# A change to a kernel

A Trainium2 kernel in raw Bass. Each change is traced through the code before it is run; then its result is given, and at the end why.

## The inputs

From the reference program:

~~~python
D_MODEL = 1024
BATCH = 1
SEQ = 256
DEPTH = 1
HEAD_DIM = 64
SB_HEADS = 8
SB_WIDTH = SB_HEADS * HEAD_DIM
RG_BLOCKS = 4
RG_BLOCK_DIM = 64
RG_WIDTH = RG_BLOCKS * RG_BLOCK_DIM
CA_HEADS = 4
CA_WIDTH = CA_HEADS * HEAD_DIM
D_MIX = SB_WIDTH + RG_WIDTH + CA_WIDTH
D_IN = 3 * SB_WIDTH + 2 * RG_WIDTH + CA_WIDTH
IN_SPLITS = (SB_WIDTH, 2 * SB_WIDTH, 3 * SB_WIDTH, 3 * SB_WIDTH + RG_WIDTH, 3 * SB_WIDTH + 2 * RG_WIDTH)
MEM_LEN = 256
CONV_WIDTH = 4
LRU_C = 8.0
SB_BLOCK = 128
N_EXPERTS = 64
TOP_K = 8
N_GROUPS = 8
TOPK_GROUPS = 4
D_EXPERT = 256
D_SHARED = 256
ROUTED_SCALE = 2.5
RMS_EPS = 1e-6
kernel_name = 'hybrid_stickbreak_rglru_memxattn_moe'
_drawn_inputs = setup_inputs
def setup_inputs(seed: int = 0) -> dict:
    key = jax.random.key(seed)
    ks = jax.random.split(key, 28)
    f = jnp.float32
    L = DEPTH
    def nrm(k, shape, fan_in):
        return jax.random.normal(k, shape, f) * fan_in ** -0.5
    def gain(k, shape):
        return 1.0 + 0.02 * jax.random.normal(k, shape, f)
    def small(k, shape):
        return 0.02 * jax.random.normal(k, shape, f)
    u = jax.random.uniform(ks[11], (L, RG_WIDTH), f, 0.9, 0.999)
    a0 = u ** (1.0 / LRU_C)
    lru_lambda = jnp.log(a0) - jnp.log1p(-a0)
    return {
        'x': jax.random.normal(ks[0], (BATCH, SEQ, D_MODEL), f),
        'mem': jax.random.normal(ks[1], (BATCH, MEM_LEN, D_MODEL), f),
        'norm_mix_g': gain(ks[2], (L, D_MODEL)),
        'norm_mem_g': gain(ks[3], (L, D_MODEL)),
        'w_in': nrm(ks[4], (L, D_MODEL, D_IN), D_MODEL),
        'conv_w': nrm(ks[5], (L, CONV_WIDTH, RG_WIDTH), CONV_WIDTH),
        'conv_b': small(ks[6], (L, RG_WIDTH)),
        'w_rgate': nrm(ks[7], (L, RG_BLOCKS, RG_BLOCK_DIM, RG_BLOCK_DIM), RG_BLOCK_DIM),
        'b_rgate': small(ks[8], (L, RG_WIDTH)),
        'w_igate': nrm(ks[9], (L, RG_BLOCKS, RG_BLOCK_DIM, RG_BLOCK_DIM), RG_BLOCK_DIM),
        'b_igate': small(ks[10], (L, RG_WIDTH)),
        'lru_lambda': lru_lambda,
        'w_mem_kv': nrm(ks[12], (L, D_MODEL, 2 * CA_WIDTH), D_MODEL),
        'q_norm_g': gain(ks[13], (L, HEAD_DIM)),
        'k_norm_g': gain(ks[14], (L, HEAD_DIM)),
        'g_out_sb': gain(ks[15], (L, SB_WIDTH)),
        'g_out_rg': gain(ks[16], (L, RG_WIDTH)),
        'g_out_ca': gain(ks[17], (L, CA_WIDTH)),
        'w_out': nrm(ks[18], (L, D_MIX, D_MODEL), D_MIX),
        'norm_ffn_g': gain(ks[19], (L, D_MODEL)),
        'w_router': nrm(ks[20], (L, D_MODEL, N_EXPERTS), D_MODEL),
        'router_bias': 0.01 * jax.random.normal(ks[21], (L, N_EXPERTS), f),
        'w_gate_e': nrm(ks[22], (L, N_EXPERTS, D_MODEL, D_EXPERT), D_MODEL),
        'w_up_e': nrm(ks[23], (L, N_EXPERTS, D_MODEL, D_EXPERT), D_MODEL),
        'w_down_e': nrm(ks[24], (L, N_EXPERTS, D_EXPERT, D_MODEL), D_EXPERT),
        'w_gate_sh': nrm(ks[25], (L, D_MODEL, D_SHARED), D_MODEL),
        'w_up_sh': nrm(ks[26], (L, D_MODEL, D_SHARED), D_MODEL),
        'w_down_sh': nrm(ks[27], (L, D_SHARED, D_MODEL), D_SHARED),
    }
def setup_inputs(seed=0):
    import zlib
    import numpy as np
    out = dict(_drawn_inputs(seed))
    spreads = {}
    factors = {'b_rgate': 3.591, 'b_igate': 2.779}
    for name, (base, spread) in spreads.items():
        noise = np.random.default_rng([zlib.crc32(name.encode()), seed]).standard_normal(out[name].shape)
        drawn = base * np.exp(spread * noise) if base else spread * noise
        out[name] = __import__('jax').numpy.asarray(drawn.astype(out[name].dtype))
    for name, factor in factors.items():
        out[name] = (out[name] * factor).astype(out[name].dtype)
    return out
~~~

## The kernel

This version passes the check below. Parts that the changes do not touch are left out, as marked.

~~~python
import concourse.bass as bass
from concourse import mybir
from contextlib import ExitStack
def hybrid_decoder_layer(
    nc: bass.Bass,
    x, mem, norm_mix_g, norm_mem_g, w_in, conv_w, conv_b, w_rgate, b_rgate, w_igate, b_igate, lru_lambda,
    w_mem_kv, q_norm_g, k_norm_g, g_out_sb, g_out_rg, g_out_ca, w_out, norm_ffn_g, w_router, router_bias,
    w_gate_e, w_up_e, w_down_e, w_gate_sh, w_up_sh, w_down_sh, out,
):
    F32, F32R, BF16, I32 = mybir.dt.float32, mybir.dt.float32r, mybir.dt.bfloat16, mybir.dt.int32
    ALU = mybir.AluOpType
    ACT = mybir.ActivationFunctionType
    AX = mybir.AxisListType
    P = 128
    _, SEQ, D = x.shape
    NT = SEQ // P
    KD = D // P
    HD = 64
    SB, RG, CA = 512, 256, 256
    SB_HEADS, CA_HEADS = SB // HD, CA // HD
    NE, GROUPS, DE = w_router.shape[2], 8, w_gate_e.shape[3]
    EG = NE // GROUPS
    KH = DE // P
    SLOTS = 64
    PAIRS = NE // 2
# ... lines 26 to 28 left out
    RING = 4
    WARM_UP = 8
    KB = 1024
    base = (nc.sbuf_base + 31) // 32 * 32
# ... lines 33 to 37 left out
    def at(name, offset, shape, dt=F32):
# ... lines 39 to 49 left out
    ring_gu = [at(f"ring_gu{s}", o_ring + 24 * KB * s, [P, 2, KD, DE]) for s in range(RING)]
    ring_d = [at(f"ring_d{s}", o_ring + 24 * KB * s + 16 * KB, [P, KH, D]) for s in range(RING)]
# ... lines 52 to 85 left out
    yhi = at("yhi", o_R + 16 * KB, [P, D], F32R)
    ylo = at("ylo", o_R + 20 * KB, [P, D], F32R)
# ... lines 88 to 97 left out
    pick = [at(f"pick{b}", o_V + 4 * KB * b, [P, NT, 8 * SLOTS], F32R) for b in range(2)]
# ... lines 99 to 110 left out
    ov_xg = at("ov_xg", o_O + 8 * KB, [P, KD, P])
    g_ffn = at("g_ffn", o_O + 12 * KB + 2080 + 2 * KB, [P, D])
    rt = Space(o_O + 8 * KB)
# ... lines 114 to 118 left out
    rt = Space(o_O + 12 * KB)
    score = rt("score", [P, NT, NE])
    choice = rt("choice", [P, NT, NE])
    rt = Space(o_O + 12 * KB + 2080 + 6 * KB)
    cand = rt("cand", [P, NT, NE])
    repl = rt("repl", [P, NT, NE])
    gatew = rt("gatew", [P, NT, NE])
    rt = Space(o_O + 12 * KB + 2080 + 8 * KB)
    e_h = rt("e_h", [P, KH, P])
    e_sg = rt("e_sg", [P, DE])
# ... lines 129 to 136 stand in the diff
    ones_b = r("ones_b", [P, P], BF16)
    vecs = r("vecs", [42, P])
    vec = r("vec", [P, 42])
    zeros = r("zeros", [P, SEQ])
    iota1 = r("iota1", [P, SEQ + SLOTS])
    wg_r = r("wg_r", [P, 2, HD])
# ... lines 143 to 149 stand in the diff
    lam = r("lam", [P, 8, 2])
    mx = r("mx", [P, 2, 4])
# ... lines 152 to 159 stand in the diff
        ps = ctx.enter_context(nc.psum_tensor("ps", [P, 8, 512], F32))
        U, T, Y, ACC = 0, 1, (2, 3), (4, 5, 6, 7)
        (
            x_loaded, mem_loaded, vec_loaded, wg_loaded, wV_loaded, kv_loaded, wo_loaded, x1_loaded,
            gffn_loaded, rt_loaded, rb_loaded, consts, zeroed, ssq_act, std_act, xn_dve, vec_ps, vec_dve,
# ... lines 165 to 176 stand in the diff
            rt_loaded rb_loaded consts zeroed ssq_act std_act xn_dve vec_ps vec_dve xT_ps xT_act xT_dve
# ... lines 178 to 188 stand in the diff
        wR_loaded = [ctx.enter_context(nc.semaphore(f"wR_loaded{g}")) for g in range(3)]
        gu_loaded = [ctx.enter_context(nc.semaphore(f"gu_loaded{i}")) for i in range(RING)]
        d_loaded = [ctx.enter_context(nc.semaphore(f"d_loaded{i}")) for i in range(RING)]
        block = ctx.enter_context(nc.Block())
        owner = ["act" if n % 2 == 0 else "dve" for n in range(18)]
# ... lines 194 to 214 left out
        def slot(j):
            return (j + 1) % RING
        def fills(it, j):
            return 4 * it + (j + 1) // RING + 1
# ... lines 219 to 223 left out
        def _(sp):
            def cols(c, n):
                return w_in[0][:, c:c + n].rearrange("(k p) n -> p k n", p=P)
            sp.dma_start(x_in[:], x[0].rearrange("(t p) d -> p t d", p=P)).then_inc(x_loaded, 16)
# ... lines 228 to 230 left out
            for v, n in ((norm_mix_g[0], 8), (norm_mem_g[0], 8), (g_out_sb[0], 4), (g_out_rg[0], 2), (g_out_ca[0], 2),
                         (conv_w[0].rearrange("t c -> (t c)"), 8), (conv_b[0], 2), (b_rgate[0], 2), (b_igate[0], 2),
                         (lru_lambda[0], 2)):
                sp.dma_start(vecs[at_row:at_row + n, :], rows(v, n)).then_inc(vec_loaded, 16)
                at_row += n
            for i, v in enumerate((q_norm_g[0], k_norm_g[0])):
                for half in range(2):
                    sp.dma_start(vecs[QN + i:QN + i + 1, half * HD:(half + 1) * HD], rows(v, 1)).then_inc(vec_loaded, 16)
            for g in range(4):
                sp.dma_start(wA[g][:], cols(256 * g, 256)).then_inc(wA_loaded[g], 16)
            sp.dma_start(mem_in[:], mem[0].rearrange("(t p) d -> p t d", p=P)).then_inc(mem_loaded, 16)
            sp.dma_start(wV[:], cols(2 * SB, SB)).then_inc(wV_loaded, 16)
            for g in (2, 0, 1):
                if g == 0:
                    sp.dma_start(w_kv[:], w_mem_kv[0].rearrange("(k p) n -> p k n", p=P)).then_inc(kv_loaded, 16)
                sp.dma_start(wR[g][:], cols(3 * SB + 256 * g, 256)).then_inc(wR_loaded[g], 16)
            sp.wait_ge(unit_ps, 10)
            load_expert(sp, 1, w_gate_e[0, 0], w_up_e[0, 0], w_down_e[0, 0])
            sp.wait_ge(unit_ps, 14)
            sp.dma_start(wo[:], w_out[0].rearrange("(k p) n -> p k n", p=P)).then_inc(wo_loaded, 16)
            sp.wait_ge(o_ps, SB_HEADS)
            load_expert(sp, 0, w_gate_sh[0], w_up_sh[0], w_down_sh[0])
            sp.wait_ge(unit_ps, 20)
            for e in (1, 2):
# ... lines 255 to 266 stand in the diff
                        n = slot(2 * half + side)
                        sp.dma_start(ring_gu[n][:, 0], w_gate_e[0, bass.ds(e, 1)].rearrange("o (p k) n -> p (o k) n", k=KD)).then_inc(gu_loaded[n], 16)
                        sp.dma_start(ring_gu[n][:, 1], w_up_e[0, bass.ds(e, 1)].rearrange("o (p k) n -> p (o k) n", k=KD)).then_inc(gu_loaded[n], 16)
                    sp.wait_ge(y_ps, 2 * p + 2)
# ... lines 271 to 276 stand in the diff
                    sp.wait_ge(out_dve, 2 * t + half + 1)
                    c = slice(half * 512, (half + 1) * 512)
                    sp.dma_start(out[0, t * P:(t + 1) * P, c], x1[:, t, c]).then_inc(stored, 16)
            sp.wait_ge(stored, 16 * 2 * NT)
        @block.gpsimd
        def _(pool):
            chain = [0]
            def link(ins):
                chain[0] += 1
                ins.then_inc(pool_chain, 1)
                pool.wait_ge(pool_chain, chain[0])
            def diagonal(t, value_off, cmp, lo, n):
                return pool.affine_select(out=t, in_=t, compare_op=cmp, fill=value_off, base=lo, pattern=[[-1, n]],
                                          channel_multiplier=1)
            pool.memset(stat[:, 14:15], 0.0).then_inc(consts, 1)
            link(pool.memset(ident[:], 0.0))
            link(pool.memset(zeros[:], 0.0))
            link(pool.memset(ones[:], 1.0))
# ... lines 295 to 301 stand in the diff
            link(pool.iota(iota1[:], pattern=[[1, SEQ + SLOTS]], base=1, channel_multiplier=0,
                           allow_small_or_imprecise_dtypes=True))
            pool.memset(grp[:], HUGE).then_inc(consts, 1)
            pool.wait_ge(memT_ps, 4)
            for b in range(2):
# ... lines 307 to 309 left out
            pool.memset(stat[:, 15:16], 0.0).then_inc(zeroed, 1)
            for kind, h in walk:
# ... lines 312 to 314 left out
                for t, off in ((keep[h % 2], 1.0), (beta[h % 2], 0.0)):
                    for c in (0, 2):
                        last = pool.affine_select(out=t[:, c * P:(c + 1) * P], in_=t[:, c * P:(c + 1) * P],
                                                  compare_op=ALU.is_gt, fill=off, base=0, pattern=[[-1, P]],
                                                  channel_multiplier=1)
# ... lines 320 to 327 left out
            pool.tensor_tensor(y_sq[:, 0, :], y_sq[:, 0, :], y_sq[:, 1, :], ALU.add).then_inc(ysum_pool, 1)
# ... lines 329 to 338 left out
        def _(act):
            chain = [0]
            def link(ins):
                chain[0] += 1
                ins.then_inc(act_chain, 1)
                act.wait_ge(act_chain, chain[0])
# ... lines 345 to 369 left out
            def evac(n):
# ... lines 371 to 385 left out
                else:
                    dst, bias = (rg_r, BR) if n == 20 else (rg_i, BI)
# ... lines 388 to 467 left out
            act.wait_ge(rg_dve, 1)
# ... lines 469 to 484 left out
            for t in range(NT):
                act.wait_ge(rt_ps, t + 1)
                nc.scalar.activation(score[:, t, :], ps[:, 4 + t, 0:NE], ACT.Sigmoid).then_inc(score_act, 1)
                act.wait_ge(s_gu_ps, t + 1)
                nc.scalar.activation(s_sg[:, t, :], ps[:, 6 + t, 0:DE], ACT.Silu).then_inc(s_sg_act, 1)
            for t in range(NT):
                nc.scalar.copy(xhi[:, t], xn2[:, t]).then_inc(split_act, 1)
# ... lines 492 to 520 stand in the diff
                    act.wait_ge(pt_ps, p + 2)
                    nc.scalar.copy(S[j % 2][:], ps[:, T, 0:SEQ]).then_inc(S_act, 1)
                    act.wait_ge(gslot_dve, 2 * p + 2)
                    for half in range(2):
                        act.wait_ge(y_ps, 2 * p + half + 1)
                        nc.scalar.mul(yhi[:, half * 512:(half + 1) * 512], ps[:, Y[half], :],
# ... lines 527 to 536 stand in the diff
            def link(ins):
                chain[0] += 1
                ins.then_inc(dve_chain, 1)
                dve.wait_ge(dve_chain, chain[0])
            def mean_eps(col, n_ssq):
                dve.wait_ge(ssq_act, n_ssq)
                nc.vector.tensor_scalar(stat[:, col + 2:col + 4], stat[:, col:col + 2], 1.0 / D, EPS, ALU.mult,
                                        ALU.add).then_inc(xn_dve, 1)
# ... lines 545 to 578 left out
            def evac(n):
                dve.wait_ge(unit_ps, n + 1)
                b = ps[:, n % 4, :]
                if n < 8:
                    dst, src = qk[:, n, :], b[:, 0:SEQ]
                elif n < 10:
                    dst, src = v_sb[:, n - 8, :], b
                elif n < 12:
                    dst, src = ca_raw[:, 0, n - 10, :], b[:, 0:CA]
                elif n < 14:
                    link(nc.vector.tensor_copy(v_ca[:, n - 12, :], b[:, CA:2 * CA]))
                    dst, src = ca_raw[:, 1, n - 12, :], b[:, 0:CA]
                elif n < 16:
                    dst, src = xpad[:, n - 14, 3:3 + SEQ], b[:, 0:SEQ]
                elif n < 18:
                    dst, src = gate[:, n - 16, :], b[:, 0:SEQ]
# ... lines 595 to 794 left out
            def shared_hidden(t):
                dve.wait_ge(s_sg_act, t + 1)
                nc.vector.tensor_tensor(s_h[:, t].rearrange("q k p -> q p k"), s_sg[:, t, :].rearrange("q (p k) -> q p k", k=KH),
                                        ps[:, 6 + t, DE:2 * DE].rearrange("q (p k) -> q p k", k=KH), ALU.mult).then_inc(s_h_dve, 1)
# ... lines 799 to 807 left out
            def shared_evac(t):
                dve.wait_ge(s_hT_ps, t + 1)
                nc.vector.tensor_copy(s_hT[:, :, t * P:(t + 1) * P],
                                      ps[:, t, 0:KH * P].rearrange("p (k q) -> p k q", k=KH)).then_inc(s_hT_dve, 1)
# ... lines 812 to 816 left out
            dve.wait_ge(count_ps, 1)
            link(nc.vector.scalar_tensor_tensor(posm[:], ps[:, 3, 0:NT * NE].rearrange("p (t e) -> p t e", t=NT), 1.0,
                                                repl[:], ALU.add, ALU.mult))
            def build_pick(o, buf):
                for t in range(NT):
                    nc.vector.tensor_tensor(
                        pick[buf][:, t, :].rearrange("p (e s) -> p e s", s=SLOTS),
                        iota1[:, 0:SLOTS].unsqueeze(1).to_broadcast([P, 8, SLOTS]),
                        posm[:, t, bass.ds(8 * o, 8)].unsqueeze(2).to_broadcast([P, 8, SLOTS]),
# ... lines 826 to 837 stand in the diff
            link(nc.vector.tensor_tensor(gatew[:], repl[:], score[:], ALU.mult))
            link(nc.vector.reduce_sum(stat[:, 4:6], gatew[:], AX.X))
            link(nc.vector.tensor_scalar(stat[:, 4:6], stat[:, 4:6], 1e-20, None, ALU.add))
# ... lines 841 to 892 stand in the diff
            def octets(it, gather_last):
                for j in range(8):
                    p, o, q, ob = 8 * it + j, 2 * it + j // 4, j % 4, j // 4
                    more = ob == 0 or gather_last
                    if q == 0 and more:
                        dve.wait_ge(pt_ps, p + 1)
# ... lines 899 to 905 stand in the diff
                    dve.wait_ge(hT_ps, p + 1)
                    hidden_T(hTs_dve)
                    dve.wait_ge(S_act, p + 2)
                    slot_gates(gslot[:, j % 2:j % 2 + 1], gslot_dve)
                    dve.wait_ge(gslot_dve, 2 * p + 2)
                    for half in range(2):
                        dve.wait_ge(yhi_act, 2 * p + half + 2)
                        c = slice(half * 512, (half + 1) * 512)
                        nc.vector.scalar_tensor_tensor(ylo[:, c], ps[:, Y[half], :], gslot[:, j % 2:j % 2 + 1],
# ... lines 915 to 926 stand in the diff
        def _(pe):
            mm = nc.tensor.matmul
            pe.wait_ge(consts, 2)
            for _ in range(WARM_UP):
                mm(ps[:, 0, 0:SEQ], ident[:], zeros[:], start=True, stop=True)
            pe.wait_ge(vec_loaded, 16 * 14)
            nc.tensor.transpose(ps[:, 3, 0:42], vecs[:], ident[0:42, 0:42]).then_inc(vec_ps, 1)
            def transposes(src, b0, sem):
                for k in range(KD):
# ... lines 936 to 938 left out
                    if k % 2:
                        last.then_inc(sem, 1)
            pe.wait_ge(xn_dve, 3)
            transposes(lambda t, k: xn[:, t, k * P:(k + 1) * P], 4, xT_ps)
            def unit(n):
# ... lines 944 to 983 left out
                elif n < 22:
# ... lines 985 to 987 left out
                    for c in range(2):
                        for half in range(2):
                            rws = slice(half * HD, (half + 1) * HD)
                            last = mm(b[rws, c * SEQ:(c + 1) * SEQ], w[rws, c, :], xc[rws, c, :], start=True, stop=True)
                elif n < 26:
                    h = n - 22
                    rws = slice(h % 2 * HD, (h % 2 + 1) * HD)
# ... lines 995 to 1012 left out
            for kind, n in walk:
# ... lines 1014 to 1018 left out
                elif kind == "z":
# ... lines 1020 to 1026 left out
                    rws = slice(n % 2 * HD, (n % 2 + 1) * HD)
# ... lines 1028 to 1130 left out
            pe.wait_ge(gu_loaded[0], 32)
# ... lines 1132 to 1139 left out
            pe.wait_ge(route_dve, 2)
# ... lines 1141 to 1145 left out
            mm(pb[:, 2 * NE:3 * NE], ones_b[:], picked[:, 1, :], start=False, stop=True).then_inc(count_ps, 1)
            pe.wait_ge(d_loaded[0], 16)
            pe.wait_ge(score_act, 2)
# ... lines 1149 to 1151 left out
            shared_down(1, 0)
            shared_down(1, 1).then_inc(s_down_ps, 1)
            def gather_chunk(k, buf, bank):
                for i, (part, t) in enumerate(((xhi, 0), (xhi, 1), (xlo, 0), (xlo, 1))):
                    last = mm(ps[:, bank, :], part[:, t, k, :], pick[buf][:, t, :], start=i == 0, stop=i == 3)
# ... lines 1157 to 1163 stand in the diff
                gather_chunk(k, 0, Y[k % 2])
            def gate_up(rows_a, rows_b, na, nb, sem, gathered=None):
                for k in range(KD):
                    if gathered is not None:
                        pe.wait_ge(xg_act if k % 2 == 0 else xg_dve, gathered + (k // 2 + 1))
                    for side, (lhs, n) in enumerate(((rows_a, na), (rows_b, nb))):
                        last = mm(ps[side * SLOTS:(side + 1) * SLOTS, U, :], lhs(k), ring_gu[n][:, :, k, :],
                                  start=k == 0, stop=k == KD - 1)
                last.then_inc(sem, 2)
            def hidden_T(h, sem):
                for kk in range(KH):
                    last = nc.tensor.transpose(ps[:, U, kk * P:(kk + 1) * P], h[:, kk, :], ident[:])
                last.then_inc(sem, 1)
            def slots_T(picks, gate_cols, sem):
                for t in range(NT):
                    nc.tensor.transpose(ps[:, T, t * P:(t + 1) * P], picks(t).bitcast(F32), ident[:])
                for t in range(NT):
                    last = mm(ps[:, T, SEQ:SEQ + 4], picks(t), gate_cols(t), start=t == 0, stop=t == NT - 1)
                last.then_inc(sem, 1)
            def down(na, nb, sem):
                for half in range(2):
                    for kk in range(KH):
                        for side, n in enumerate((na, nb)):
                            last = mm(ps[side * SLOTS:(side + 1) * SLOTS, Y[half], :],
                                      e_hT[:, kk, side * SLOTS:(side + 1) * SLOTS],
                                      ring_d[n][:, kk, half * 512:(half + 1) * 512], start=kk == 0, stop=kk == KH - 1)
                    last.then_inc(sem, 1)
            def scatter(to_token, hi, lo, sem=None, final=False):
                for t in range(NT):
                    for half in range(2):
                        for i, y in enumerate((hi, lo)):
                            last = mm(ps[:, ACC[2 * t + half], :], to_token[:, t * P:(t + 1) * P],
                                      y[:, half * 512:(half + 1) * 512], start=False, stop=final and i == 1,
                                      skip_group_check=True)
                        if final:
# ... lines 1199 to 1227 stand in the diff
                    na, nb = slot(2 * j), slot(2 * j + 1)
                    more = ob == 0 or gather_last
                    pe.wait_ge(gu_loaded[na], 32 * fills(it, 2 * j))
                    pe.wait_ge(gu_loaded[nb], 32 * fills(it, 2 * j + 1))
                    pe.wait_ge(hTs_dve, p + 1)
                    c = 2 * q * SLOTS
                    gate_up(lambda k: xg[ob][:, k, c:c + SLOTS], lambda k: xg[ob][:, k, c + SLOTS:c + 2 * SLOTS],
                            na, nb, gu_ps, 4 * o if q == 0 else None)
# ... lines 1236 to 1252 stand in the diff
                        gather_chunk(2 * q, 1 - ob, Y[0])
                        gather_chunk(2 * q + 1, 1 - ob, Y[1])
                    pe.wait_ge(h_dve, p + 1)
# ... lines 1256 to 1262 stand in the diff
                    if more:
                        pe.wait_ge(xg_act, 4 * (o + 1) + q + 1)
# ... lines 1265 to 1279 stand in the diff
def kernel(**inputs):
    import numpy as _np
    import concourse.bacc as _bacc
    from concourse import mybir as _mybir
    from concourse.bass_utils import run_bass_kernel_spmd as _run
# ... lines 1285 to 1294 left out
~~~

## The check

Each version is built for the chip and then run in the instruction-level simulator with its race detector on. The run must end, and the outputs must be finite and agree with the reference within bounds. A version can fail by a data race, a semaphore race, a deadlock, NaN or inf, wrong values, a read of memory that it has not written, or a refusal by the build. The simulator fills memory that was never written with NaN and refuses most reads of bytes that still belong to an earlier tile. The race detector takes semaphore waits and drains, with what follows from them, as order. Queue order serves between TensorE's matmuls and transposes, except in the row-tile case below; on another engine it does not order a compute instruction's write after an earlier compute instruction's read, whatever the distance. It also counts as data races, when nothing orders them, two engines on one PSUM bank and 32-partition quadrant, reads included; two matmuls from different row tiles of one tiling mode into one bank and quadrant; and two Pool instructions in which different Q7 cores both read or both write the same 16 partitions, the cores being counted from each operand's start partition. A wait on an engine's compute instruction covers its earlier compute instructions. Most reads of SBUF or PSUM bytes last written under another tensor's name are refused, padding included.

## Change 1, to the kernel above

~~~diff
--- before.py
+++ after.py
@@ -129,8 +129,6 @@
     e_hT = rt("e_hT", [P, KH, P])
     S = [rt(f"S{b}", [P, SEQ], F32R) for b in range(2)]
     ov_pick = rt("ov_pick", [P, NT, P], F32R)
-    ov_S = rt("ov_S", [P, SEQ], F32R)
-    ov_h = rt("ov_h", [P, KH, P])
     ident = r("ident", [P, P])
     ones = r("ones", [P, P])
     upper = r("upper", [P, P], BF16)
@@ -143,7 +141,8 @@
     wg_i = r("wg_i", [P, 2, HD])
     picked = r("picked", [P, NT, NE], BF16)
     posm = r("posm", [P, NT, NE])
-    gates2 = r("gates2", [P, NT, PAIRS, 4], F32R)
+    gates2 = r("gates2", [P, NT, NE, 2], F32R)
+    pair_gates = gates2[:].rearrange("p t (n two) h -> p t n (two h)", two=2)
     stat = r("stat", [P, 16])
     gslot = r("gslot", [P, 2])
     ov_gslot = r("ov_gslot", [P, 1])
@@ -152,8 +151,14 @@
     ca_rs = r("ca_rs", [P, 2, NT, CA_HEADS])
     g_rs = r("g_rs", [P, 3, NT])
     grp = r("grp", [P, NT, 16])
-    cnt_row = r("cnt_row", [1, 4, NE + 1])
-    cum = r("cum", [1, NE + 1], I32)
+    row = r("row", [P, 1])
+    cnt = r("cnt", [P, NE])
+    blk = r("blk", [P, NE])
+    end = r("end", [P, NE])
+    before = r("before", [P, NE])
+    item = r("item", [P, 4])
+    n_extra = r("n_extra", [P, 1], I32)
+    extra = r("extra", [1, 2 * P], I32)
     assert r.offset <= nc.sbuf_usable_end, r.offset - nc.sbuf_usable_end
     MIX, MEM, GOUT, CW, CB, BR, BI, LAM, QN, KN = 0, 8, 16, 24, 32, 34, 36, 38, 40, 41
     with ExitStack() as ctx:
@@ -165,12 +170,12 @@
             xT_ps, xT_act, xT_dve, memT_ps, memT_act, memT_dve, unit_ps, unit_act, unit_dve, conv_dve, z_ps,
             bc_act, mask_pool, w_dve, wT_ps, wT_act, o_ps, yT_dve, lam_act, lam_dve, gelu_dve, gelu_act,
             rg_act, camax_dve, cap_dve, oca_ps, oca_dve, yrg_dve, ysq_act, wo_ps, x1_dve, x2T_ps, x2T_act,
-            x2T_dve, split_act, split_dve, rt_ps, score_act, route_dve, count_ps, cum_dve, s_gu_ps,
+            x2T_dve, split_act, split_dve, rt_ps, score_act, route_dve, count_ps, cnt_dve, s_gu_ps,
             s_sg_act, s_h_dve, s_hT_ps, s_hT_dve, s_down_ps, pick_dve, gather_ps, xg_act, xg_dve, gu_ps,
             sg_act, h_dve, hT_ps, hTs_dve, pt_ps, S_act, gslot_dve, y_ps, yhi_act, ylo_dve,
             ov_pick_dve, ov_gather_ps, ov_xg_act, ov_xg_dve, ov_pt_ps, ov_S_act, ov_gslot_dve, ov_gu_ps,
-            ov_sg_act, ov_h_dve, ov_hT_ps, ov_hTs_dve, ov_y_ps, ov_yhi_act, ov_ylo_dve, ov_scatter_ps,
-            last_ps, out_dve, stored, act_chain, dve_chain, pool_chain, rg_dve, ca_ss_dve, ca_rt_act,
+            ov_sg_act, ov_h_dve, ov_hT_ps, ov_hTs_dve, ov_y_ps, ov_yhi_act, ov_ylo_dve, item_dve,
+            item_ps, extra_dve, last_ps, out_dve, stored, act_chain, dve_chain, pool_chain, rg_dve, ca_ss_dve, ca_rt_act,
             ca_rs_dve, gates_dve, ahi_act, alo_dve, whi_act, wlo_dve, yg_act, ysum_pool, g_rt_act,
         ) = [ctx.enter_context(nc.semaphore(name)) for name in """
             x_loaded mem_loaded vec_loaded wg_loaded wV_loaded kv_loaded wo_loaded x1_loaded gffn_loaded
@@ -178,11 +183,11 @@
             memT_ps memT_act memT_dve unit_ps unit_act unit_dve conv_dve z_ps bc_act mask_pool w_dve
             wT_ps wT_act o_ps yT_dve lam_act lam_dve gelu_dve gelu_act rg_act camax_dve cap_dve oca_ps
             oca_dve yrg_dve ysq_act wo_ps x1_dve x2T_ps x2T_act x2T_dve split_act split_dve rt_ps
-            score_act route_dve count_ps cum_dve s_gu_ps s_sg_act s_h_dve s_hT_ps s_hT_dve s_down_ps
+            score_act route_dve count_ps cnt_dve s_gu_ps s_sg_act s_h_dve s_hT_ps s_hT_dve s_down_ps
             pick_dve gather_ps xg_act xg_dve gu_ps sg_act h_dve hT_ps hTs_dve pt_ps S_act gslot_dve y_ps
             yhi_act ylo_dve ov_pick_dve ov_gather_ps ov_xg_act ov_xg_dve ov_pt_ps ov_S_act
             ov_gslot_dve ov_gu_ps ov_sg_act ov_h_dve ov_hT_ps ov_hTs_dve ov_y_ps ov_yhi_act ov_ylo_dve
-            ov_scatter_ps last_ps out_dve stored act_chain dve_chain pool_chain rg_dve ca_ss_dve
+            item_dve item_ps extra_dve last_ps out_dve stored act_chain dve_chain pool_chain rg_dve ca_ss_dve
             ca_rt_act ca_rs_dve gates_dve ahi_act alo_dve whi_act wlo_dve yg_act ysum_pool g_rt_act
         """.split()]
         wA_loaded = [ctx.enter_context(nc.semaphore(f"wA_loaded{g}")) for g in range(4)]
@@ -255,12 +260,9 @@
                 load_expert(sp, slot(e), w_gate_e[0, e], w_up_e[0, e], w_down_e[0, e])
             sp.wait_ge(s_down_ps, 1)
             load_expert(sp, slot(3), w_gate_e[0, 3], w_up_e[0, 3], w_down_e[0, 3])
-            sp.wait_ge(cum_dve, 1)
             with sp.Fori(0, (NE - 4) // 4) as i:
                 for half in range(2):
                     p = 2 * i + half
-                    done = nc.sync.value_load(cum[0:1, bass.ds(2 * p + 2, 1)], min_val=0, max_val=NE)
-                    sp.wait_ge(ov_gu_ps, 2 * done + 1)
                     sp.wait_ge(gu_ps, 2 * p + 2)
                     for side in range(2):
                         e = 4 * i + 2 * half + side + 4
@@ -271,6 +273,21 @@
                     for side in range(2):
                         e = 4 * i + 2 * half + side + 4
                         n = slot(2 * half + side)
+                        sp.dma_start(ring_d[n][:], w_down_e[0, bass.ds(e, 1)].rearrange("o (p k) n -> p (o k) n", k=KH)).then_inc(d_loaded[n], 16)
+            sp.wait_ge(extra_dve, 1)
+            n_more = nc.sync.value_load(n_extra[0:1, 0:1], min_val=0, max_val=NE // 4)
+            with nc.sync.If(n_more > 0):
+                sp.wait_ge(gu_ps, 2 * PAIRS - 2)
+                with nc.sync.Fori(0, n_more) as i:
+                    sp.wait_ge(ov_gu_ps, 2 * i + 1)
+                    e0 = nc.sync.value_load(extra[0:1, bass.ds(2 * i, 1)], min_val=0, max_val=NE - 1)
+                    e1 = nc.sync.value_load(extra[0:1, bass.ds(2 * i + 1, 1)], min_val=0, max_val=NE - 1)
+                    for n, e in ((slot(0), e0), (slot(1), e1)):
+                        sp.dma_start(ring_gu[n][:, 0], w_gate_e[0, bass.ds(e, 1)].rearrange("o (p k) n -> p (o k) n", k=KD)).then_inc(gu_loaded[n], 16)
+                        sp.dma_start(ring_gu[n][:, 1], w_up_e[0, bass.ds(e, 1)].rearrange("o (p k) n -> p (o k) n", k=KD)).then_inc(gu_loaded[n], 16)
+                    sp.wait_ge(y_ps, 2 * PAIRS - 2)
+                    sp.wait_ge(ov_y_ps, 2 * i + 1)
+                    for n, e in ((slot(0), e0), (slot(1), e1)):
                         sp.dma_start(ring_d[n][:], w_down_e[0, bass.ds(e, 1)].rearrange("o (p k) n -> p (o k) n", k=KH)).then_inc(d_loaded[n], 16)
             for t in range(NT):
                 for half in range(2):
@@ -295,7 +312,8 @@
             diagonal(ident[:], 1.0, ALU.not_equal, 0, P).then_inc(consts, 1)
             link(pool.memset(ones_b[:], 1.0))
             link(pool.memset(xpad[:, :, 0:3], 0.0))
-            link(pool.memset(cnt_row[:], 0.0))
+            link(pool.memset(before[:], 0.0))
+            link(pool.iota(row[:], pattern=[[0, 1]], base=0, channel_multiplier=1, allow_small_or_imprecise_dtypes=True))
             link(pool.memset(upper[:], 1.0))
             link(pool.affine_select(out=upper[:], in_=upper[:], compare_op=ALU.is_gt, fill=0.0, base=0,
                                     pattern=[[1, P]], channel_multiplier=-1))
@@ -492,29 +510,23 @@
             for i in range(KD // 2):
                 act.wait_ge(gather_ps, 2 * i + 1)
                 nc.scalar.copy(xg[0][:, 2 * i, :], ps[:, Y[0], :]).then_inc(xg_act, 1)
-            def overflow(p):
-                lo = nc.scalar.value_load(cum[0:1, bass.ds(2 * p, 1)], min_val=0, max_val=NE)
-                hi = nc.scalar.value_load(cum[0:1, bass.ds(2 * p + 2, 1)], min_val=0, max_val=NE)
-                with nc.scalar.If(hi > lo):
-                    with nc.scalar.Fori(lo, hi) as j:
-                        act.wait_ge(ov_gather_ps, 2 * j + 1)
-                        nc.scalar.copy(ov_xg[:, 0:4, :], ps[:, Y[0], :].rearrange("p (a b) -> p a b", a=4)).then_inc(ov_xg_act, 1)
-                        act.wait_ge(ov_pt_ps, j + 1)
-                        nc.scalar.copy(ov_S[:], ps[:, T, 0:SEQ]).then_inc(ov_S_act, 1)
-                        act.wait_ge(ov_gu_ps, 2 * j + 3)
-                        act.wait_ge(h_dve, p + 1)
-                        nc.scalar.activation(e_sg[:], ps[:, U, 0:DE], ACT.Silu).then_inc(ov_sg_act, 1)
-                        act.wait_ge(ov_gslot_dve, 2 * j + 2)
-                        for half in range(2):
-                            act.wait_ge(ov_y_ps, 2 * j + half + 1)
-                            nc.scalar.mul(yhi[:, half * 512:(half + 1) * 512], ps[:, Y[half], :],
-                                          ov_gslot[:]).then_inc(ov_yhi_act, 1)
+            def extra_pair(i):
+                act.wait_ge(ov_gather_ps, 2 * i + 1)
+                nc.scalar.copy(ov_xg[:, 0:4, :], ps[:, Y[0], :].rearrange("p (a b) -> p a b", a=4)).then_inc(ov_xg_act, 1)
+                act.wait_ge(ov_pt_ps, i + 1)
+                nc.scalar.copy(S[0][:], ps[:, T, 0:SEQ]).then_inc(ov_S_act, 1)
+                act.wait_ge(ov_gu_ps, 2 * i + 3)
+                nc.scalar.activation(e_sg[:], ps[:, U, 0:DE], ACT.Silu).then_inc(ov_sg_act, 1)
+                act.wait_ge(ov_gslot_dve, 2 * i + 2)
+                for half in range(2):
+                    act.wait_ge(ov_y_ps, 2 * i + half + 2)
+                    nc.scalar.mul(yhi[:, half * 512:(half + 1) * 512], ps[:, Y[half], :],
+                                  ov_gslot[:]).then_inc(ov_yhi_act, 1)
             def octets(it, gather_last):
                 for j in range(8):
                     p, o, q, ob = 8 * it + j, 2 * it + j // 4, j % 4, j // 4
                     act.wait_ge(gu_ps, 2 * p + 2)
                     nc.scalar.activation(e_sg[:], ps[:, U, 0:DE], ACT.Silu).then_inc(sg_act, 1)
-                    overflow(p)
                     if ob == 0 or gather_last:
                         act.wait_ge(gather_ps, 8 * (o + 1) + 2 * q + 1)
                         nc.scalar.copy(xg[1 - ob][:, 2 * q, :], ps[:, Y[0], :]).then_inc(xg_act, 1)
@@ -527,10 +539,14 @@
                                       gslot[:, j % 2:j % 2 + 1]).then_inc(yhi_act, 1)
             act.sem_inc(S_act, 1)
             act.sem_inc(yhi_act, 1)
-            act.wait_ge(cum_dve, 1)
             with act.Fori(0, PAIRS // 8 - 1) as it:
                 octets(it, True)
             octets(PAIRS // 8 - 1, False)
+            act.wait_ge(extra_dve, 1)
+            n_more = nc.scalar.value_load(n_extra[0:1, 0:1], min_val=0, max_val=NE // 4)
+            with nc.scalar.If(n_more > 0):
+                with nc.scalar.Fori(0, n_more) as i:
+                    extra_pair(i)
         @block.vector
         def _(dve):
             chain = [0]
@@ -826,12 +842,7 @@
                         ALU.is_equal).then_inc(pick_dve, 1)
             shared_evac(1)
             build_pick(0, 0)
-            cr = cnt_row
-            link(nc.vector.tensor_scalar(cr[:, 1, 0:NE], ps[0:1, 3, 2 * NE:3 * NE], float(SLOTS), None, ALU.is_gt))
-            link(nc.vector.tensor_scalar(cr[:, 2, 0:NE], ps[0:1, 3, 2 * NE:3 * NE], float(SLOTS + P), None, ALU.is_gt))
-            link(nc.vector.tensor_tensor(cr[:, 1, 0:NE], cr[:, 1, 0:NE], cr[:, 2, 0:NE], ALU.add))
-            link(nc.vector.tensor_tensor_scan(cr[:, 0, 1:NE + 1], cr[:, 1, 0:NE], cr[:, 3, 0:NE], 0.0, ALU.add, ALU.add))
-            nc.vector.tensor_copy(cum[:], cr[:, 0, :]).then_inc(cum_dve, 1)
+            nc.vector.tensor_copy(cnt[:], ps[:, 3, 2 * NE:3 * NE]).then_inc(cnt_dve, 1)
             for t in range(NT):
                 dve.wait_ge(split_act, t + 1)
                 nc.vector.tensor_tensor(xlo[:, t], xn2[:, t], xhi[:, t].bitcast(F32), ALU.subtract).then_inc(split_dve, 1)
@@ -841,52 +852,61 @@
             link(nc.vector.reciprocal(stat[:, 4:6], stat[:, 4:6]))
             for t in range(NT):
                 link(nc.vector.tensor_scalar(gatew[:, t, :], gatew[:, t, :], stat[:, 4 + t:5 + t], 2.5, ALU.mult, ALU.mult))
-            g4 = gatew[:].rearrange("p t (n two) -> p t n two", two=2)
-            link(nc.vector.tensor_copy(gates2[:, :, :, 0:2], g4))
-            nc.vector.tensor_tensor(gates2[:, :, :, 2:4], g4, gates2[:, :, :, 0:2].bitcast(F32),
+            g1 = gatew[:].unsqueeze(3)
+            link(nc.vector.tensor_copy(gates2[:, :, :, 0:1], g1))
+            nc.vector.tensor_tensor(gates2[:, :, :, 1:2], g1, gates2[:, :, :, 0:1].bitcast(F32),
                                     ALU.subtract).then_inc(gates_dve, 1)
             for i in range(KD // 2):
                 dve.wait_ge(gather_ps, 2 * i + 2)
                 nc.vector.tensor_copy(xg[0][:, 2 * i + 1, :], ps[:, Y[1], :]).then_inc(xg_dve, 1)
-            dve.wait_ge(cum_dve, 1)
-            def slot_gates(dst, sem, sides=(0, 1)):
-                for part, side in enumerate(sides):
-                    rws = slice(part * SLOTS, (part + 1) * SLOTS)
-                    nc.vector.reduce_sum(dst[rws], ps[rws, T, SEQ + side:SEQ + side + 3:2], AX.X).then_inc(sem, 1)
+            def list_extra():
+                dve.wait_ge(cnt_dve, 1)
+                link(nc.vector.tensor_scalar(blk[:], cnt[:], float(SLOTS), None, ALU.is_gt))
+                for more in (2, 3):
+                    link(nc.vector.scalar_tensor_tensor(blk[:], cnt[:], float(more * SLOTS), blk[:], ALU.is_gt, ALU.add))
+                link(nc.vector.tensor_tensor_scan(end[:], blk[:], before[:], 0.0, ALU.add, ALU.add))
+                link(nc.vector.tensor_scalar(before[:], end[:], row[:], None, ALU.is_le))
+                link(nc.vector.reduce_sum(item[:, 0:1], before[:], AX.X))
+                link(nc.vector.tensor_tensor(blk[:], blk[:], before[:], ALU.mult))
+                link(nc.vector.reduce_sum(item[:, 1:2], blk[:], AX.X))
+                link(nc.vector.tensor_scalar(item[:, 2:3], item[:, 0:1], float(NE), float(SEQ), ALU.is_ge, ALU.mult))
+                link(nc.vector.tensor_tensor(item[:, 1:2], row[:], item[:, 1:2], ALU.subtract))
+                link(nc.vector.tensor_scalar(item[:, 1:2], item[:, 1:2], float(SLOTS), float(SLOTS), ALU.mult, ALU.add))
+                link(nc.vector.tensor_scalar(item[:, 1:2], item[:, 1:2], float(SEQ), item[:, 2:3], ALU.min, ALU.max))
+                link(nc.vector.tensor_scalar(item[:, 0:1], item[:, 0:1], float(NE - 1), None, ALU.min))
+                nc.vector.tensor_copy(item[:, 3:4], item[:, 1:2]).then_inc(item_dve, 1)
+                link(nc.vector.tensor_scalar(end[:, 0:1], end[:, NE - 1:NE], 0.5, 0.25, ALU.mult, ALU.add))
+                link(nc.vector.tensor_scalar(end[:, 0:1], end[:, 0:1], 8388608.0, None, ALU.add))
+                link(nc.vector.tensor_scalar(end[:, 0:1], end[:, 0:1], -8388608.0, None, ALU.add))
+                link(nc.vector.tensor_copy(n_extra[:], end[:, 0:1]))
+            def slot_gates(dst, sem):
+                for side in range(2):
+                    rws = slice(side * SLOTS, (side + 1) * SLOTS)
+                    nc.vector.reduce_sum(dst[rws], ps[rws, T, SEQ + 2 * side:SEQ + 2 * side + 2], AX.X).then_inc(sem, 1)
             def hidden(dst, sem):
                 nc.vector.tensor_tensor(dst[:].rearrange("q k p -> q p k"), e_sg[:].rearrange("q (p k) -> q p k", k=KH),
                                         ps[:, U, DE:2 * DE].rearrange("q (p k) -> q p k", k=KH), ALU.mult).then_inc(sem, 1)
             def hidden_T(sem):
                 nc.vector.tensor_copy(e_hT[:], ps[:, U, 0:2 * P].rearrange("p (k t) -> p k t", k=KH)).then_inc(sem, 1)
-            def overflow(p):
-                c0 = nc.vector.value_load(cum[0:1, bass.ds(2 * p, 1)], min_val=0, max_val=NE)
-                c2 = nc.vector.value_load(cum[0:1, bass.ds(2 * p + 2, 1)], min_val=0, max_val=NE)
-                with nc.vector.If(c2 > c0):
-                    c1 = nc.vector.value_load(cum[0:1, bass.ds(2 * p + 1, 1)], min_val=0, max_val=NE)
-                    for side, lo, hi in ((0, c0, c1), (1, c1, c2)):
-                        with nc.vector.If(hi > lo):
-                            with nc.vector.Fori(lo, hi) as j:
-                                overflow_item(2 * p + side, side, j, j - lo)
-            def overflow_item(e, side, j, c):
-                dve.wait_ge(ov_scatter_ps, j + 1)
-                first = nc.s_assert_within(
-                    c * P + SLOTS, SLOTS, SLOTS + P,
-                    skip_runtime_bounds_check_because="an expert has at most 256 tokens, so at most two items")
-                for t in range(NT):
-                    nc.vector.tensor_tensor(ov_pick[:, t, :], iota1[:, bass.ds(first, P)],
-                                            posm[:, t, bass.ds(e, 1)].to_broadcast([P, P]),
-                                            ALU.is_equal).then_inc(ov_pick_dve, 1)
-                dve.wait_ge(ov_gather_ps, 2 * j + 2)
+            def extra_pair(i):
+                for side in range(2):
+                    e = nc.vector.value_load(extra[0:1, bass.ds(2 * i + side, 1)], min_val=0, max_val=NE - 1)
+                    first = nc.vector.value_load(extra[0:1, bass.ds(2 * i + (P + side), 1)], min_val=SLOTS, max_val=SEQ)
+                    for t in range(NT):
+                        nc.vector.tensor_tensor(ov_pick[:, t, side * SLOTS:(side + 1) * SLOTS], iota1[:, bass.ds(first, SLOTS)],
+                                                posm[:, t, bass.ds(e, 1)].to_broadcast([P, SLOTS]),
+                                                ALU.is_equal).then_inc(ov_pick_dve, 1)
+                dve.wait_ge(ov_gather_ps, 2 * i + 2)
                 nc.vector.tensor_copy(ov_xg[:, 4:8, :], ps[:, Y[1], :].rearrange("p (a b) -> p a b", a=4)).then_inc(ov_xg_dve, 1)
-                dve.wait_ge(ov_S_act, j + 1)
-                slot_gates(ov_gslot[:], ov_gslot_dve, (side, side))
-                dve.wait_ge(ov_sg_act, j + 1)
-                hidden(ov_h, ov_h_dve)
-                dve.wait_ge(ov_hT_ps, j + 1)
+                dve.wait_ge(ov_S_act, i + 1)
+                slot_gates(ov_gslot[:], ov_gslot_dve)
+                dve.wait_ge(ov_sg_act, i + 1)
+                hidden(e_h, ov_h_dve)
+                dve.wait_ge(ov_hT_ps, i + 1)
                 hidden_T(ov_hTs_dve)
-                dve.wait_ge(ov_gslot_dve, 2 * j + 2)
+                dve.wait_ge(ov_gslot_dve, 2 * i + 2)
                 for half in range(2):
-                    dve.wait_ge(ov_yhi_act, 2 * j + half + 1)
+                    dve.wait_ge(ov_yhi_act, 2 * i + half + 1)
                     c = slice(half * 512, (half + 1) * 512)
                     nc.vector.scalar_tensor_tensor(ylo[:, c], ps[:, Y[half], :], ov_gslot[:], yhi[:, c].bitcast(F32),
                                                    ALU.mult, ALU.subtract).then_inc(ov_ylo_dve, 1)
@@ -899,7 +919,6 @@
                         build_pick(o + 1, 1 - ob)
                     dve.wait_ge(sg_act, p + 1)
                     hidden(e_h, h_dve)
-                    overflow(p)
                     if more:
                         dve.wait_ge(gather_ps, 8 * (o + 1) + 2 * q + 2)
                         nc.vector.tensor_copy(xg[1 - ob][:, 2 * q + 1, :], ps[:, Y[1], :]).then_inc(xg_dve, 1)
@@ -915,12 +934,20 @@
                                                        yhi[:, c].bitcast(F32), ALU.mult, ALU.subtract).then_inc(ylo_dve, 1)
             dve.sem_inc(hTs_dve, 1)
             dve.sem_inc(ylo_dve, 1)
+            list_extra()
             with dve.Fori(0, PAIRS // 8 - 1) as it:
                 octets(it, True)
+            dve.wait_ge(item_ps, 1)
+            nc.vector.tensor_copy(extra[:], ps[0:1, T, 0:2 * P]).then_inc(extra_dve, 1)
             octets(PAIRS // 8 - 1, False)
+            dve.wait_ge(extra_dve, 1)
+            n_more = nc.vector.value_load(n_extra[0:1, 0:1], min_val=0, max_val=NE // 4)
+            with nc.vector.If(n_more > 0):
+                with nc.vector.Fori(0, n_more) as i:
+                    extra_pair(i)
             for t in range(NT):
                 for half in range(2):
-                    dve.wait_ge(last_ps, 2 * t + half + 1)
+                    dve.wait_ge(last_ps, 4 * n_more + (2 * t + half + 1))
                     c = slice(half * 512, (half + 1) * 512)
                     nc.vector.tensor_tensor(x1[:, t, c], x1[:, t, c], ps[:, ACC[2 * t + half], :], ALU.add).then_inc(out_dve, 1)
         @block.tensor
@@ -1157,7 +1184,7 @@
                 last.then_inc(gather_ps, 1)
             pe.wait_ge(split_dve, 2)
             pe.wait_ge(pick_dve, 2)
-            pe.wait_ge(cum_dve, 1)
+            pe.wait_ge(cnt_dve, 1)
             for k in range(KD):
                 if k >= 2:
                     pe.wait_ge(xg_act if k % 2 == 0 else xg_dve, k // 2)
@@ -1199,29 +1226,38 @@
                             last.then_inc(sem, 1)
                 if sem is not None and not final:
                     last.then_inc(sem, 1)
-            def overflow_item(p, j, n, d_fill):
-                pe.wait_ge(ov_pick_dve, 2 * j + 2)
-                pe.wait_ge(gates_dve, 1)
+            def extra_pair(i):
+                na, nb = slot(0), slot(1)
+                pe.wait_ge(ov_pick_dve, 4 * i + 4)
                 for k in range(KD):
                     for t in range(NT):
                         last = mm(ps[:, Y[k // 4], k % 4 * P:(k % 4 + 1) * P], xn2[:, t, k, :],
                                   ov_pick[:, t, :].bitcast(F32), start=t == 0, stop=t == NT - 1)
                     if k % 4 == 3:
                         last.then_inc(ov_gather_ps, 1)
-                slots_T(lambda t: ov_pick[:, t, :], lambda t: gates2[:, t, bass.ds(p, 1), :], ov_pt_ps)
-                pe.wait_ge(h_dve, p + 1)
-                pe.wait_ge(ov_xg_act, j + 1)
-                pe.wait_ge(ov_xg_dve, j + 1)
-                gate_up(lambda k: ov_xg[:, k, 0:SLOTS], lambda k: ov_xg[:, k, SLOTS:P], n, n, ov_gu_ps)
-                pe.wait_ge(ov_h_dve, j + 1)
-                hidden_T(ov_h, ov_hT_ps)
-                pe.wait_ge(d_loaded[n], d_fill)
-                pe.wait_ge(ov_hTs_dve, j + 1)
-                down(n, n, ov_y_ps)
-                pe.wait_ge(ov_yhi_act, 2 * j + 2)
-                pe.wait_ge(ov_ylo_dve, 2 * j + 2)
-                pe.wait_ge(ov_S_act, j + 1)
-                scatter(ov_S, yhi, ylo, ov_scatter_ps)
+                for t in range(NT):
+                    nc.tensor.transpose(ps[:, T, t * P:(t + 1) * P], ov_pick[:, t, :].bitcast(F32), ident[:])
+                for side in range(2):
+                    e = nc.tensor.value_load(extra[0:1, bass.ds(2 * i + side, 1)], min_val=0, max_val=NE - 1)
+                    for t in range(NT):
+                        last = mm(ps[:, T, SEQ + 2 * side:SEQ + 2 * side + 2], ov_pick[:, t, :],
+                                  gates2[:, t, bass.ds(e, 1), :], start=t == 0, stop=t == NT - 1)
+                last.then_inc(ov_pt_ps, 1)
+                pe.wait_ge(gu_loaded[na], 32 * (i + fills(PAIRS // 2, 0)))
+                pe.wait_ge(gu_loaded[nb], 32 * (i + fills(PAIRS // 2, 1)))
+                pe.wait_ge(ov_xg_act, i + 1)
+                pe.wait_ge(ov_xg_dve, i + 1)
+                gate_up(lambda k: ov_xg[:, k, 0:SLOTS], lambda k: ov_xg[:, k, SLOTS:P], na, nb, ov_gu_ps)
+                pe.wait_ge(ov_h_dve, i + 1)
+                hidden_T(e_h, ov_hT_ps)
+                pe.wait_ge(d_loaded[na], 16 * (i + fills(PAIRS // 2, 0)))
+                pe.wait_ge(d_loaded[nb], 16 * (i + fills(PAIRS // 2, 1)))
+                pe.wait_ge(ov_hTs_dve, i + 1)
+                down(na, nb, ov_y_ps)
+                pe.wait_ge(ov_yhi_act, 2 * i + 2)
+                pe.wait_ge(ov_ylo_dve, 2 * i + 2)
+                pe.wait_ge(ov_S_act, i + 1)
+                scatter(S[0], yhi, ylo, last_ps, final=True)
             def octets(it, gather_last):
                 for j in range(8):
                     p, o, q, ob = 8 * it + j, 2 * it + j // 4, j % 4, j // 4
@@ -1236,17 +1272,6 @@
                     pe.wait_ge(yhi_act, 2 * p + 1)
                     pe.wait_ge(ylo_dve, 2 * p + 1)
                     pe.wait_ge(S_act, p + 1)
-                    if j == 0:
-                        pe.wait_ge(zeroed, 2)
-                    scatter(S[(j + 1) % 2], yhi, ylo)
-                    c0 = nc.tensor.value_load(cum[0:1, bass.ds(2 * p, 1)], min_val=0, max_val=NE)
-                    c2 = nc.tensor.value_load(cum[0:1, bass.ds(2 * p + 2, 1)], min_val=0, max_val=NE)
-                    with nc.tensor.If(c2 > c0):
-                        c1 = nc.tensor.value_load(cum[0:1, bass.ds(2 * p + 1, 1)], min_val=0, max_val=NE)
-                        for side, (lo, hi) in enumerate(((c0, c1), (c1, c2))):
-                            with nc.tensor.If(hi > lo):
-                                with nc.tensor.Fori(lo, hi) as item:
-                                    overflow_item(p, item, (na, nb)[side], 16 * fills(it, 2 * j + side))
                     if more:
                         if q == 0:
                             pe.wait_ge(pick_dve, 2 * (o + 2))
@@ -1256,7 +1281,10 @@
                     hidden_T(e_h, hT_ps)
                     if j == 0:
                         pe.wait_ge(gates_dve, 1)
-                    slots_T(lambda t: pick[ob][:, t, c:c + 2 * SLOTS], lambda t: gates2[:, t, bass.ds(p, 1), :], pt_ps)
+                    slots_T(lambda t: pick[ob][:, t, c:c + 2 * SLOTS], lambda t: pair_gates[:, t, bass.ds(p, 1), :], pt_ps)
+                    if j == 0:
+                        pe.wait_ge(zeroed, 2)
+                    scatter(S[(j + 1) % 2], yhi, ylo)
                     pe.wait_ge(d_loaded[na], 16 * fills(it, 2 * j))
                     pe.wait_ge(d_loaded[nb], 16 * fills(it, 2 * j + 1))
                     pe.wait_ge(hTs_dve, p + 2)
@@ -1265,15 +1293,26 @@
                         pe.wait_ge(xg_dve, 4 * (o + 1) + q + 1)
                     down(na, nb, y_ps)
             pe.sem_inc(pt_ps, 1)
-            pe.sem_inc(ov_scatter_ps, 1)
             pe.sem_inc(ov_gu_ps, 1)
+            pe.sem_inc(ov_y_ps, 1)
             with pe.Fori(0, PAIRS // 8 - 1) as it:
                 octets(it, True)
+            pe.wait_ge(item_dve, 1)
+            pe.wait_ge(S_act, PAIRS - 7)
+            pe.wait_ge(gslot_dve, 2 * (PAIRS - 8))
+            for i in range(2):
+                last = mm(ps[0:1, T, i * P:(i + 1) * P], item[:, i:i + 1], ident[:], start=True, stop=True)
+            last.then_inc(item_ps, 1)
+            pe.wait_ge(extra_dve, 1)
             octets(PAIRS // 8 - 1, False)
             pe.wait_ge(yhi_act, 2 * PAIRS + 1)
             pe.wait_ge(ylo_dve, 2 * PAIRS + 1)
             pe.wait_ge(S_act, PAIRS + 1)
             scatter(S[(PAIRS + 1) % 2], yhi, ylo, last_ps, final=True)
+            n_more = nc.tensor.value_load(n_extra[0:1, 0:1], min_val=0, max_val=NE // 4)
+            with nc.tensor.If(n_more > 0):
+                with nc.tensor.Fori(0, n_more) as i:
+                    extra_pair(i)
 _INS = ['x', 'mem', 'norm_mix_g', 'norm_mem_g', 'w_in', 'conv_w', 'conv_b', 'w_rgate', 'b_rgate', 'w_igate', 'b_igate',
         'lru_lambda', 'w_mem_kv', 'q_norm_g', 'k_norm_g', 'g_out_sb', 'g_out_rg', 'g_out_ca', 'w_out', 'norm_ffn_g',
         'w_router', 'router_bias', 'w_gate_e', 'w_up_e', 'w_down_e', 'w_gate_sh', 'w_up_sh', 'w_down_sh']
~~~

### Trace

1. The hunks, in order:
 - Tensors: `ov_S`, `ov_h`, `cnt_row` and `cum` go. `gates2` becomes `[P, NT, NE, 2]` with the view `pair_gates`. `row`, `cnt`, `blk`, `end`, `before`, `item`, `n_extra` and `extra` are added.
 - Semaphores: `cnt_dve`, `item_dve`, `item_ps`, `extra_dve` replace `cum_dve` and `ov_scatter_ps`.
 - SP: the overflow wait leaves the 15-trip loop; a tail reloads slots 1 and 2 for extra pairs.
 - Pool: memset `before`, iota `row`.
 - ACT: `overflow` becomes `extra_pair`, after all octets.
 - DVE: `cnt` copied from bank 3; new `gates2` layout; `list_extra`; `extra` copied from bank T=1; `extra_pair`; the final wait gains `4 * n_more`.
 - PE: `scatter` moves behind `slots_T`; two item matmuls go into bank 1; `extra_pair` runs at the end; `ov_y_ps` is pre-incremented.

2. Gate layout. Columns of expert e are now (hi, lo). `pair_gates` puts e even hi, lo, then e odd hi, lo in four columns, and `slot_gates` sums `SEQ + 2*side : SEQ + 2*side + 2`. Side 0 sums the even expert, side 1 the odd one. `gates_dve` is still waited at j == 0. Consistent.

3. `list_extra` arithmetic. `blk[e]` = (cnt>64)+(cnt>128)+(cnt>192). The scan over a zeroed `before` gives inclusive sums. For row r, `item0` counts experts with `end <= r`, which is the expert of item r; `item1` is r minus the blocks before it, times 64 plus 64. A first item gives 64, and `iota1[64:128]` holds 65..128, the next 64 positions. A third gives 192, reading 193..256. Past the end, `item0` = 64 makes `item2` = 256, so `first` = 256 and `iota1[256:320]` = 257..320, inside its 320 columns and matching nothing. The expert is clamped to 63. All steps are linked, so the same-engine stale read that the Trainium skill describes for VectorE does not arise.

4. Count rounding. total*0.5+0.25, then plus and minus 2^23 in separate instructions: 0 gives 0, 1 gives 0.75→1, 2 gives 1.25→1, 3 gives 1.75→2. That is ceil(total/2). With 2048 assignments total stays below 32, so `max_val=NE // 4` = 16 holds.

5. Does the item transpose collide in bank 1? After 24 pairs PE waits `S_act` >= 25 (one pre-increment plus 24 copies) and `gslot_dve` >= 48. Both bank-1 readers are finished. DVE's copy follows `item_ps`, and PE waits `extra_dve` before the last octet. DVE can reach `item_ps` since pair 23's `y_ps` precedes it on PE. `[128,1]` by `[128,128]` in F32 into one partition is a legal matmul. Closed by `pe.wait_ge(extra_dve, 1)`.

6. Does `n_extra` reach all readers? It is linked before the octets; the later `extra_dve` covers it, and SP, ACT and DVE wait on that directly. PE waited too. Ordered.

7. Moved scatter. It reads S, yhi and ylo of pair p-1. ACT overwrites yhi only after `y_ps` 2p+half+1, which is issued behind the scatter. S for pair p goes to the other buffer; the buffer it replaces was read by the scatter of trip p-1, ahead of this `pt_ps`. At p = 0 the wait on `zeroed` still stands directly before the scatter. S[0] may now be written by ACT before that wait; whether the zeroing touches S[0] is in left-out lines.

8. Bank 3 handover. `cnt` is copied after `count_ps`; PE waits `cnt_dve` before gathering into banks 2 and 3. Every partition has the counts, as `ones_b` is the stationary operand. Closed.

9. SP tail guards. `slot(0)` = 1, `slot(1)` = 2. Pair 30 (j=6) uses slots 1 and 2; pair 31 uses 3 and 0. `gu_ps` gains 2 per pair, so 2*32-2 = 62 means pairs 0..30 are done; `y_ps` likewise. Reusing slots 1 and 2 is safe. For i = 0, `ov_gu_ps` >= 1 and `ov_y_ps` >= 1 come from the pre-increments. For i = 1 both need 3, that is, the first extra pair's gate_up and down.

10. Weight counts on PE. `fills(it, j)` returns `4 * it + (j + 1) // RING + 1`, where `it` counts octet pairs: `p = 8 * it + j`, 16 experts per trip. Slot 1 receives experts 0, 4, ..., 60: 16 fills. Check of the last: it=3, j=12 gives 12+3+1 = 16, so `gu_loaded[1]` ends at 32*16 = 512. The first extra load makes 544, fill 17. One trip past the end is it = 4 = PAIRS // 8, giving fills(4, 0) = 17.

11. The added line is `pe.wait_ge(gu_loaded[na], 32 * (i + fills(PAIRS // 2, 0)))`. PAIRS = 32, so `PAIRS // 2` = 16, and fills(16, 0) = 64+0+1 = 65. The wait asks for 32*65 = 2080. Is there any other source of increments? For slot 1: the first load, the 15-trip loop, and one per extra pair. At i = 0 the value is 544. SP's next trip waits `ov_gu_ps` >= 3, which only the gate_up behind this PE wait supplies. Even with all 16 possible extras loaded the value would be 1024. Slot 2 has the same constant: fills(16, 1) = 65 against 17. The down waits ask for 16*65 = 1040 against 272.

12. What else then stops? ACT sits at `ov_gu_ps` >= 3 and DVE at `ov_sg_act` >= 1. DVE's final `last_ps` wait is never reached, so `out_dve` stays 0, and SP never stores. A complete hang.

13. Does the branch run? It needs `n_extra` > 0, an expert with more than 64 of 256 tokens. The mean is 2048/64 = 32. Independent tokens would give a spread near 5, and 65 would be out of reach. Tokens are not independent here: the cross-attention output is an average over the same 256 memory rows with normalized q and k, hence largely shared, and it is then rescaled to unit size by its own output norm before `w_out`. The shared part may be around a tenth of the router input's variance, shifting expert logits by about 0.3 of their spread. Selection near the top eighth lies at about 1.15; a shift of 0.48 raises an expert's rate to a quarter, 64 tokens. Among 64 experts several such shifts are expected, and group selection amplifies them. The branch is likely taken, though the counts cannot be computed on paper.

14. Rest of `extra_pair`: `last_ps` gains 4 in the main final scatter and 4 per extra, matching `4 * n_more + (2 * t + half + 1)`. S[0] is free, because ACT's copy into it waits for `ov_pt_ps`, which PE raises behind the scatters that read S[0]. `ov_pick` is rewritten only after `ov_yhi_act`, which follows PE's reads. These close.

15. Weighing: the one firm fault is the fill constant, 65 where 17 loads exist. It hangs on every schedule once any expert exceeds 64 tokens; with no such expert the branch is skipped and the rest appears sound. The forecast is a deadlock at PE's `gu_loaded[1]` wait, with the input dependence as the remaining doubt.

Verdict before the run: it deadlocks (chance of passing: 17 in 100).

### Result

The version deadlocked.

~~~text
DeadlockException: Deadlock detected!
simulate(): machine quiescent with 8 timeline(s) still parked — deadlock:
  The program has branches, so an instruction said to be still to come may never run.
  Core 0: PE is stuck at I-3972 (EventSemaphore, just before kernel.py:1197): gu_loaded1 (Sem224) is 544 and must be >= 2080. Everything found on this core that adds to it has run; SP I-336 (DMACopy, kernel.py:287) is the last in program order.
  Core 0: SP is stuck at I-352 (DMACopy, kernel.py:296): out_dve (Sem199) is 0 and must be >= 1. DVE I-2014 (TensorTensor, kernel.py:952) would add 1, but comes 9 instructions after I-1997, where DVE is stuck; 3 more instructions would add to it.
  Core 0: DVE is stuck at I-1997 (TensorTensor, kernel.py:887): ov_sg_act (Sem188) is 0 and must be >= 1. ACT I-1013 (Activation, kernel.py:519) would add 1, but ACT is stuck at it.
  Core 0: ACT is stuck at I-1013 (Activation, kernel.py:519): ov_gu_ps (Sem187) is 1 and must be >= 3. PE I-3992 (Matmult, kernel.py:1197) would add 2, but comes 18 instructions after I-3972, where PE is stuck.
  Core 0: PL is stuck at I-4041 (EventSemaphore, just after kernel.py:355): barrier_Pool_Activation_PE_DVE_SP_gather (Sem96) is 0 and must be >= 4. PE I-4034 (Drain) would add 1, but comes 44 instructions after I-3972, where PE is stuck; 3 more instructions would add to it.
~~~

## Trying a fix

Step 11 found this: `gu_loaded1` stands at 544 = 32 * 17 and PE asks for 2080 = 32 * 65. `fills` counts trips of eight pairs, so its argument must be `PAIRS // 8`. Slot 2 and both `d_loaded` waits repeat the slip.

~~~diff
--- before.py
+++ after.py
@@ -1244,6 +1244,6 @@
                                   gates2[:, t, bass.ds(e, 1), :], start=t == 0, stop=t == NT - 1)
                 last.then_inc(ov_pt_ps, 1)
-                pe.wait_ge(gu_loaded[na], 32 * (i + fills(PAIRS // 2, 0)))
-                pe.wait_ge(gu_loaded[nb], 32 * (i + fills(PAIRS // 2, 1)))
+                pe.wait_ge(gu_loaded[na], 32 * (i + fills(PAIRS // 8, 0)))
+                pe.wait_ge(gu_loaded[nb], 32 * (i + fills(PAIRS // 8, 1)))
                 pe.wait_ge(ov_xg_act, i + 1)
                 pe.wait_ge(ov_xg_dve, i + 1)
@@ -1251,6 +1251,6 @@
                 pe.wait_ge(ov_h_dve, i + 1)
                 hidden_T(e_h, ov_hT_ps)
-                pe.wait_ge(d_loaded[na], 16 * (i + fills(PAIRS // 2, 0)))
-                pe.wait_ge(d_loaded[nb], 16 * (i + fills(PAIRS // 2, 1)))
+                pe.wait_ge(d_loaded[na], 16 * (i + fills(PAIRS // 8, 0)))
+                pe.wait_ge(d_loaded[nb], 16 * (i + fills(PAIRS // 8, 1)))
                 pe.wait_ge(ov_hTs_dve, i + 1)
                 down(na, nb, ov_y_ps)
~~~

Both slots now ask for fill 17 + i: 544 and 272 at i = 0, which the tail loads supply. SP's next loads wait for `ov_gu_ps` and `ov_y_ps` increments issued behind these PE waits, so no count runs ahead. The rest of `extra_pair` has not yet run. Its counts for `ov_hT_ps`, `ov_y_ps`, `ov_yhi_act` and `last_ps` add up, and banks and buffers look guarded. A hidden race or wrong value there is the remaining risk, a modest one. Chance of passing: 88 in 100.

The patched version passed the check.

The run confirms that the four corrected counts let the extra pair finish with outputs inside the bounds; the patched version was not run on a chip. The patch cures the fault: each wait still covers its load, and no overlap or part of the change is given up. The message shows SP past a single trip of its extra loop, so the waits at i = 1 and later rest on the arithmetic alone.

## Why change 1 failed

The deciding rule is code arithmetic: a wait for at least a count passes only once the increments reach that count, and here every load still to come waits on work behind the wait; `fills` takes the octet loop's trip index. Before the change, `overflow_item` received `16 * fills(it, 2 * j + side)` from inside that loop, so the unit was right. A chip would hang too: the Trainium skill's page on debugging hangs names an unsatisfiable semaphore wait as a cause.

The trace in hindsight. The forecast of the trace was right. Step 11 decided it, and step 12 named the places where ACT, DVE and SP park. Step 3 says too much in that all steps are linked: the copy into `item[:, 3:4]` only increments `item_dve`. Nothing on DVE reads that column, so the step's conclusion stands.

Step 13, that some expert exceeds 64 tokens, was a statistical guess; the run settles it, since the extra load ran, once. Step 7 left open whether the zeroing touches S[0], which rests on left-out lines; the patched version keeps that order and was not refused. Its pass also bears out steps 9 and 14 for one extra pair, and no second fault showed.

To carry over. When a helper that turns a loop index into a cumulative semaphore count is called outside its loop, recompute its argument in the helper's own unit and compare the result with the increments actually issued, especially in a branch that only some inputs take.
